# Stick-breaking attention rewritten by summation by parts: reversed scan with its own mask, differenced values, and a shifted-value correction

A Trainium2 kernel in Tile, reviewed for correctness before it was run.

## The reference

~~~python
import math
import jax, jax.numpy as jnp
from jax import lax
import numpy as np
D_MODEL = 1024
BATCH = 1
SEQ = 2048
DEPTH = 1
D_MIX = D_MODEL
CONV_CH = D_MIX // 2
CONV_GROUPS = 8
CONV_WIDTH = 31
SB_HEADS = 8
SB_HEAD_DIM = 64
SB_WIDTH = SB_HEADS * SB_HEAD_DIM
Q_BLOCK = 128
D_FF = int(math.ceil((8 * D_MODEL / 3) / 256) * 256)
IN_COLS = 2 * CONV_CH + 3 * SB_WIDTH
EPS = 1e-6
kernel_name = "hymba_conformer_stickbreaking_sandwich"
def _rmsnorm(x, g):
    xf = x.astype(jnp.float32)
    y = xf * lax.rsqrt(jnp.mean(xf * xf, axis=-1, keepdims=True) + EPS)
    return (y * g.astype(jnp.float32)).astype(x.dtype)
def _layernorm(x, g, b):
    xf = x.astype(jnp.float32)
    mu = jnp.mean(xf, axis=-1, keepdims=True)
    var = jnp.mean(jnp.square(xf - mu), axis=-1, keepdims=True)
    y = (xf - mu) * lax.rsqrt(var + EPS)
    return (y * g.astype(jnp.float32) + b.astype(jnp.float32)).astype(x.dtype)
def _conformer_conv(val, gate, conv_w, conv_b, ln_g, ln_b):
    glu = val * jax.nn.sigmoid(gate)
    padded = jnp.pad(glu, ((0, 0), (CONV_WIDTH - 1, 0), (0, 0)))
    y = lax.conv_general_dilated(
        padded, conv_w.astype(glu.dtype), window_strides=(1,), padding="VALID",
        dimension_numbers=("NWC", "WIO", "NWC"), feature_group_count=CONV_CH)
    y = y + conv_b
    y = _layernorm(y, ln_g, ln_b)
    return jax.nn.silu(y)
def _stick_breaking(q, k, v):
    B, S = q.shape[0], q.shape[1]
    scale = 1.0 / math.sqrt(SB_HEAD_DIM)
    qh = jnp.transpose(q, (0, 2, 1, 3))
    kh = jnp.transpose(k, (0, 2, 1, 3))
    vh = jnp.transpose(v, (0, 2, 1, 3))
    nb = S // Q_BLOCK
    q_blocks = jnp.transpose(qh.reshape(B, SB_HEADS, nb, Q_BLOCK, SB_HEAD_DIM), (2, 0, 1, 3, 4))
    starts = jnp.arange(nb, dtype=jnp.int32) * Q_BLOCK
    key_pos = jnp.arange(S, dtype=jnp.int32)
    def one_block(args):
        qb, t0 = args
        z = jnp.einsum("bhqd,bhkd->bhqk", qb, kh,
                       preferred_element_type=jnp.float32) * scale
        q_pos = t0 + jnp.arange(Q_BLOCK, dtype=jnp.int32)
        mask = key_pos[None, :] < q_pos[:, None]
        log_beta = jax.nn.log_sigmoid(z)
        log_1m_beta = jnp.where(mask, jax.nn.log_sigmoid(-z), 0.0)
        between = lax.cumsum(log_1m_beta, axis=3, reverse=True) - log_1m_beta
        attn = jnp.where(mask, jnp.exp(log_beta + between), 0.0)
        return jnp.einsum("bhqk,bhkd->bhqd", attn.astype(vh.dtype), vh)
    out = lax.map(one_block, (q_blocks, starts))
    out = jnp.transpose(out, (1, 0, 3, 2, 4))
    return out.reshape(B, S, SB_HEADS, SB_HEAD_DIM)
def setup_inputs(seed: int = 0) -> dict:
    key = jax.random.key(seed)
    ks = jax.random.split(key, 16)
    nrm = jax.random.normal
    def gain(k, shape):
        return 1.0 + 0.05 * nrm(k, shape, jnp.float32)
    return {
        "x": nrm(ks[0], (BATCH, SEQ, D_MODEL), jnp.float32),
        "g_pre_mix": gain(ks[1], (DEPTH, D_MODEL)),
        "w_in": nrm(ks[2], (DEPTH, D_MODEL, IN_COLS), jnp.float32) * D_MODEL ** -0.5,
        "conv_w": nrm(ks[3], (DEPTH, CONV_WIDTH, 1, CONV_CH), jnp.float32) * CONV_WIDTH ** -0.5,
        "conv_b": 0.02 * nrm(ks[4], (DEPTH, CONV_CH), jnp.float32),
        "conv_ln_g": gain(ks[5], (DEPTH, CONV_CH)),
        "conv_ln_b": 0.02 * nrm(ks[6], (DEPTH, CONV_CH), jnp.float32),
        "attn_norm_g": gain(ks[7], (DEPTH, SB_HEADS, SB_HEAD_DIM)),
        "w_out": nrm(ks[8], (DEPTH, D_MIX, D_MODEL), jnp.float32) * D_MIX ** -0.5,
        "g_post_mix": gain(ks[9], (DEPTH, D_MODEL)),
        "g_pre_ffn": gain(ks[10], (DEPTH, D_MODEL)),
        "w_gate": nrm(ks[11], (DEPTH, D_MODEL, D_FF), jnp.float32) * D_MODEL ** -0.5,
        "w_up": nrm(ks[12], (DEPTH, D_MODEL, D_FF), jnp.float32) * D_MODEL ** -0.5,
        "w_down": nrm(ks[13], (DEPTH, D_FF, D_MODEL), jnp.float32) * D_FF ** -0.5,
        "g_post_ffn": gain(ks[14], (DEPTH, D_MODEL)),
    }
def reference(x, g_pre_mix, w_in, conv_w, conv_b, conv_ln_g, conv_ln_b, attn_norm_g,
              w_out, g_post_mix, g_pre_ffn, w_gate, w_up, w_down, g_post_ffn):
    B, S, _ = x.shape
    h = x
    for l in range(DEPTH):
        a = _rmsnorm(h, g_pre_mix[l])
        u = jnp.einsum("bsd,dc->bsc", a, w_in[l])
        c_val = u[..., :CONV_CH]
        c_gate = u[..., CONV_CH:2 * CONV_CH]
        qkv = u[..., 2 * CONV_CH:].reshape(B, S, 3, SB_HEADS, SB_HEAD_DIM)
        conv_out = _conformer_conv(c_val, c_gate, conv_w[l], conv_b[l], conv_ln_g[l], conv_ln_b[l])
        attn_out = _stick_breaking(qkv[:, :, 0], qkv[:, :, 1], qkv[:, :, 2])
        attn_out = _rmsnorm(attn_out, attn_norm_g[l]).reshape(B, S, SB_WIDTH)
        mixed = jnp.concatenate([conv_out, attn_out], axis=-1)
        y = jnp.einsum("bsc,cd->bsd", mixed, w_out[l])
        h = h + _rmsnorm(y, g_post_mix[l])
        f_in = _rmsnorm(h, g_pre_ffn[l])
        gt = jnp.einsum("bsd,df->bsf", f_in, w_gate[l])
        up = jnp.einsum("bsd,df->bsf", f_in, w_up[l])
        f = jnp.einsum("bsf,fd->bsd", jax.nn.silu(gt) * up, w_down[l])
        h = h + _rmsnorm(f, g_post_ffn[l])
    return h
_drawn_inputs = setup_inputs
def setup_inputs(seed=0):
    import zlib
    import numpy as np
    out = dict(_drawn_inputs(seed))
    spreads = {}
    factors = {'conv_b': 3.474, 'conv_ln_b': 6.38}
    for name, (base, spread) in spreads.items():
        noise = np.random.default_rng([zlib.crc32(name.encode()), seed]).standard_normal(out[name].shape)
        drawn = base * np.exp(spread * noise) if base else spread * noise
        out[name] = __import__('jax').numpy.asarray(drawn.astype(out[name].dtype))
    for name, factor in factors.items():
        out[name] = (out[name] * factor).astype(out[name].dtype)
    return out
~~~

## The kernel before

This version passed the check below.

Parts that the change does not touch are left out, as marked.

~~~python
from contextlib import ExitStack
import heapq
from itertools import cycle
import concourse.bass as bass
import concourse.tile as tile
from concourse import mybir
from concourse.masks import make_identity
from concourse._compat import with_exitstack
F32 = mybir.dt.float32
F32R = mybir.dt.float32r
BF16 = mybir.dt.bfloat16
AF = mybir.ActivationFunctionType
ALU = mybir.AluOpType
AX = mybir.AxisListType
PSUM = bass.MemoryType.PSUM
DRAM = bass.MemoryType.DRAM
P = 128
S = 2048
D = 1024
KT = D // P
CH = 512
CB = CH // P
NH = 8
DH = 64
FF = 2816
NF = FF // P
G = 512
NG = S // G
TT = G // P
CW = 31
PAD = CW - 1
EPS = 1e-6
NEG = -1e30
NOM = 4
NA = 6
PLAN = (
    ("prep", 0, 6, ("scaled", 0, 0, 0)),
    ("in", 0, 110, ("stats", 1, 8, 1), ("turned", 1, 15, 1)),
    ("prep", 1, 6),
    ("in", 1, 110, ("stats", 2, 14, 1)),
    ("mixc", 0, 0),
    ("outc", 0, 22),
    ("mixa", 0, 0),
    ("outa", 0, 22, ("turned", 2, 0, 1)),
# ... lines 45 to 64 left out
ATTN = ((46, 0.0), (850, 1.0))
TAPS = ((30, 0.0), (130, 0.168), (170, 0.25), (280, 0.418), (320, 0.5), (460, 0.668), (500, 0.75), (800, 0.918), (860, 1.0))
SUMS = ((330, 0.0), (900, 1.0))
# ... lines 68 to 72 left out
LAG = 4
TAPLAG = 8
FOLD = 3
BACK = 5
class Side:
    def __init__(self, gen, scale=1.0, makes=()):
        self.gen = gen
        self.makes = set(makes)
        self.scale = scale
        self.pos = 0.0
        self.wait = None
        self.over = False
    def step(self):
        if self.over or (self.wait is not None and not self.wait()):
            return False
# ... lines 88 to 95 left out
        else:
            self.pos += r * self.scale
        return True
    def reach(self, pos):
        while self.pos < pos and self.step():
            pass
def beside(main, total, sides):
    starts = [sd.pos for sd, _ in sides]
    now = 0.0
    for r in main:
        if callable(r):
            while not r():
                if not any([sd.step() for sd, _ in sides if r.lacks() & sd.makes]):
                    raise RuntimeError("nothing can go on")
            continue
# ... lines 111 to 114 left out
RATE, ISSUE, AHEAD, LAND = 350.0, 450.0, 700.0, 5000.0
LINK = {("DVE", "PE"): 57, ("PE", "Activation"): 70, ("Activation", "DVE"): 33, ("Activation", "PE"): 54,
# ... lines 117 to 119 left out
HOP = 60.0
FLIGHT = 8
ROUNDS = 12
OVER = (("attn", "late"), ("mixed", "ffnt"), ("psum", "fpsum"))
# ... lines 124 to 128 left out
def width(a):
    n = 1
    for _, c in a.ap[1:]:
        n *= int(c)
    return n
def box(a):
    t = a.bass_ap.tensor
    size = size_of(a.dtype)
    dims = [(int(s), int(n)) for s, n in a.ap]
    row = size_of(t.dtype)
    for n in list(t.shape)[1:]:
        row *= int(n)
    p0, f0 = divmod(int(a.bass_ap.offset), row // size)
    cur = [(f0, f0 + 1)]
    for s, n in sorted((d for d in dims[1:] if d[1] > 1), key=lambda d: abs(d[0])):
        step = abs(s)
        w = cur[-1][1] - cur[0][0]
        back = s * (n - 1) if s < 0 else 0
        low = [(x + back, y + back) for x, y in cur]
        if step <= w * 2 and len(cur) == 1 or n * len(cur) > 16:
            cur = [(low[0][0], low[-1][1] + step * (n - 1))]
        else:
            cur = [(x + step * k, y + step * k) for k in range(n) for x, y in low]
    return p0, p0 + dims[0][1], [(x * size, y * size) for x, y in cur]
def meet(a, b):
# ... lines 154 to 157 left out
def cost(i, kind, eng, ins, outs):
# ... lines 159 to 186 left out
    if kind == "InstTensorTensor":
        b = 426 + 148 * n if n < 16 else (2.0 if "mult" in str(i.op) else 2.36) * n + 125
    else:
        b = 172 if n == 1 else 280
    return b, b + 65
class Op:
    def __init__(self, n, ins, eng, dma, busy, late, size):
        self.n, self.ins, self.eng, self.dma = n, ins, eng, dma
        self.busy, self.late, self.size = busy, late, size
        self.after, self.behind, self.tiles = set(), set(), set()
class Graph:
    def __init__(self, insts):
        self.ops, self.root, self.order, self.users = [], {}, {}, {}
        seen = {}
        for i in insts:
# ... lines 202 to 206 left out
            eng, dma = str(i.engine).split(".")[-1], kind == "InstDMACopy"
            busy, late = (ISSUE, 0) if dma else cost(i, kind, eng, ins, outs)
            o = Op(len(self.ops), i, eng, dma, busy, late, width(outs[0]) * int(outs[0].ap[0][1]) * 4)
            uses = [(a.bass_ap.tensor, box(a), place(a), w) for aps, w in ((ins, False), (outs, True)) for a in aps
                    if hasattr(a.bass_ap.tensor, "tag_meta")]
            for t, b, sp, w in uses:
                if sp != bass.MemoryType.DRAM and t.name not in o.tiles:
                    o.tiles.add(t.name)
                    self.users.setdefault(t.name, []).append(o.n)
# ... lines 216 to 219 left out
                for old, lst in ((True, writes), (False, reads if w else ())):
                    for q, c, wrote in lst:
                        if sp == bass.MemoryType.PSUM or meet(b, c):
                            same = q.eng == eng and not q.dma
                            (o.behind if same and (eng == "PE" or not (old and wrote)) else o.after).add(q.n)
# ... lines 225 to 263 left out
    def forward(self, ops, prio, slots=True):
# ... lines 265 to 311 left out
        while ev:
# ... lines 313 to 336 left out
            while look:
# ... lines 338 to 342 left out
                while ready[e]:
# ... lines 344 to 359 left out
                    else:
                        stop[n] = t + o.late
                    heapq.heappush(ev, (busy[e], 1, n, tuple(iss[n])))
                    for lag, then in fin[n].items():
                        heapq.heappush(ev, (stop[n] + lag, 2, n, tuple(then)))
                    if slots:
                        heapq.heappush(ev, (stop[n] + HOP, 3, n, ()))
                    break
                for h in held:
# ... lines 369 to 371 left out
    def backward(self, start, stop, came):
        N = len(self.ops)
        rev = [Op(N - 1 - o.n, None, o.eng, o.dma, o.busy, o.late, o.size) for o in self.ops]
        for o in self.ops:
            for p in o.after:
# ... lines 377 to 395 left out
ONLY = mybir.DependencyInfo(mybir.DependencyClass.NoSync, mybir.DependencyReason.SCHED_ONLY)
HELD = mybir.DependencyInfo(mybir.DependencyClass.Sync, mybir.DependencyReason.ANTI)
def in_order(tc, g, later):
    prev = {}
    for o in sorted(g.ops, key=lambda o: g.start[o.n]):
        if o.eng in prev:
            tc.add_manual_dep(o.ins, prev[o.eng].ins.name, ONLY)
        prev[o.eng] = o
    ends = {}
    for tag, names in g.order.items():
# ... lines 406 to 410 left out
    for i in later:
        for a in i.outs:
# ... lines 413 to 415 left out
            for e, m in ends[t.tag].items():
                tc.add_manual_dep(i, g.ops[m].ins.name, ONLY if e == str(i.engine).split(".")[-1] else HELD)
@with_exitstack
def layer_kernel(ctx: ExitStack, tc: tile.TileContext, x, xT, g_pre_mix, w_in, conv_w, conv_b, ln_g, ln_b,
                 attn_g, w_out, g_post_mix, g_pre_ffn, w_gate, w_up, w_down, g_post_ffn, out):
    nc = tc.nc
    cp = ctx.enter_context(tc.tile_pool(name="consts", bufs=1))
    dp = ctx.enter_context(tc.tile_pool(name="scratch", bufs=1, space=DRAM))
    cc = ctx.enter_context(tc.tile_pool(name="mixconsts", bufs=1))
    sp = ctx.enter_context(tc.tile_pool(name="small", bufs=2))
    wp = ctx.enter_context(tc.tile_pool(name="weights", bufs=2))
    rp = ctx.enter_context(tc.tile_pool(name="rows", bufs=3))
    mm = ctx.enter_context(tc.tile_pool(name="mm", bufs=2, space=PSUM))
    idr = cp.tile([P, P], F32R, name="idr")
    id32 = idr.bitcast(F32)
    nhalf = cp.tile([P, 8], F32, name="nhalf")
    nc.gpsimd.memset(nhalf, -0.5)
    rstd1 = cp.tile([P, S // P], F32, name="rstd1")
    rstd2 = cp.tile([P, S // P], F32, name="rstd2")
    hd = [dp.tile([P, D], F32, name=f"hd{t}") for t in range(S // P)]
    waiting = []
    def const(pool, name, src, shape):
        t = pool.tile(shape, F32, name=name)
# ... lines 439 to 445 left out
    def bank(name):
        return mm.tile([P, G], F32, tag="mm", name=name)
    def ev(name, dt=F32, n=G):
        return rp.tile([P, n], dt, tag="ev", name=name, bufs=4)
    def row(name):
        return rp.tile([P, D], F32, tag="row", name=name, bufs=4)
    def gain(src):
        t = rp.tile([P, D], F32, tag="gain", name="gain", bufs=1)
        nc.sync.dma_start(t, src.partition_broadcast(P))
        return t
    def rstd_of(dst, ss, n, tag="ms", bufs=4):
        w = dst.shape[-1]
        m = sp.tile([P, 8], F32, tag=tag, name=tag, bufs=bufs)
        nc.gpsimd.tensor_scalar(m[:, 0:w], ss, 1.0 / n, EPS, ALU.mult, ALU.add)
        nc.gpsimd.tensor_tensor(dst, m[:, 0:w], nhalf[:, 0:w], ALU.pow)
    def rms_of(dst, src, junk=None):
        ss = sp.tile([P, 1], F32, tag="ss", name="ss", bufs=4)
        nc.scalar.activation(ev("junk", BF16, D) if junk is None else junk, src, AF.Square, accum_out=ss)
        rstd_of(dst, ss, D)
    kept = {}
    def load_w(w):
        src, n = w
        H = wp.tile([P, D], F32R, tag="wH", name="wH", bufs=3)
        L = wp.tile([P, D], F32R, tag="wL", name="wL", bufs=3)
        key = id(src), n
        raw = wp.tile([P, D], F32, tag="raw", name="raw")
        nc.sync.dma_start(raw, src[n])
        nc.scalar.activation(H, raw, AF.Copy)
        if key in kept:
            nc.sync.dma_start(L.bitcast(F32), kept[key])
            return H, L
        nc.gpsimd.tensor_tensor(L, raw, H.bitcast(F32), ALU.subtract)
        kept[key] = dp.tile([P, D], F32, name=f"wL_{len(kept)}")
        nc.sync.dma_start(kept[key], L.bitcast(F32))
        return H, L
    def half_w(w):
        src, n = w
        r = wp.tile([P, D], F32, tag="raw", name="raw")
        H = wp.tile([P, D], F32R, tag="wH", name="wH", bufs=3)
        L = wp.tile([P, D], F32R, tag="wL", name="wL", bufs=3)
        nc.sync.dma_start(r[:, 0:G], src[n][:, G:2 * G])
        nc.scalar.activation(H[:, 0:G], r[:, 0:G], AF.Copy)
        nc.gpsimd.tensor_tensor(L[:, 0:G], r[:, 0:G], H[:, 0:G].bitcast(F32), ALU.subtract)
        return H, L
    class Weights:
# ... lines 491 to 501 left out
    def split(ps, H, L):
        nc.scalar.activation(H, ps, AF.Copy)
        nc.vector.tensor_tensor(L, ps, H.bitcast(F32), ALU.subtract)
    def dense(pss, WH, WL, aH, aL):
        for k in range(KT):
            kc = slice(k * P, (k + 1) * P)
            for t, ps in enumerate(pss):
                nc.tensor.matmul(ps, WL[:, kc], aH[t](k), start=k == 0, stop=False)
# ... lines 510 to 513 left out
    def to_col(rows, k, Hs, Ls, g, banks=bank):
# ... lines 515 to 517 left out
        H = Hs[k // 4][:, k % 4, :]
        nc.scalar.activation(H, ps, AF.Copy, scale=g[:, k:k + 1])
        nc.vector.scalar_tensor_tensor(Ls[k // 4][:, k % 4, :], ps, g[:, k:k + 1], H.bitcast(F32), ALU.mult,
                                       ALU.subtract)
    A = ExitStack()
    M = ExitStack()
    edge = ctx.enter_context(tc.tile_pool(name="edge", bufs=1, side="right"))
    nc.gpsimd.memset(edge.tile([P, 56], F32, name="edge"), 0.0)
    cm = M.enter_context(tc.tile_pool(name="mixed", bufs=1, side="right"))
    xp = ctx.enter_context(tc.tile_pool(name="acts", bufs=1))
    C = ExitStack()
    fup = C.enter_context(tc.tile_pool(name="sums", bufs=1))
    vp = C.enter_context(tc.tile_pool(name="conv", bufs=1))
    ap = A.enter_context(tc.tile_pool(name="attn", bufs=2))
    pp = A.enter_context(tc.tile_pool(name="psum", bufs=2, space=PSUM))
    cw = const(cc, "cw", conv_w, [P, CB, CW])
    small4 = cc.tile([P, 4, CB], F32, name="small4")
    cb_, ag, lng, lnb = (small4[:, i, :] for i in range(4))
    waiting += [(cb_, conv_b), (ag, attn_g)]
    waiting += [(v, w.rearrange("(c p) -> p c", p=P)) for v, w in ((lng, ln_g), (lnb, ln_b))]
    gpf = const(cc, "gpf", g_pre_ffn, [P, KT])
    ident = ev("ident")[:, 0:P]
    make_identity(nc, ident)
    nc.vector.tensor_copy(idr, ident)
    msk = cc.tile([P, P], F32, name="msk")
    nc.gpsimd.memset(msk, NEG)
    nc.gpsimd.affine_select(msk, msk, pattern=[[1, P]], compare_op=ALU.is_ge, fill=0.0, base=0,
                            channel_multiplier=-1)
    one = cc.tile([P, 1], F32, name="one")
    nc.gpsimd.memset(one, 1.0)
    gl = []
    for c in range(CB):
        t = vp.tile([P, PAD + G], F32, name=f"glu{c}")
        nc.gpsimd.memset(t[:, 0:PAD], 0.0)
        gl.append(t)
    qd = {}
    kd = {}
    vd = {}
    for g in range(NG):
        for h in range(NH):
            qd[h, g] = dp.tile([2, DH, G], F32R, name=f"qd{h}_{g}")
            kd[h, g] = dp.tile([P, G], F32R, name=f"kd{h}_{g}")
        for p in range(CB):
            vd[p, g] = dp.tile([P, 2, G], F32R, name=f"vd{p}_{g}")
    done = set()
    class need:
        def __init__(self, *what):
            self.what = what
# ... lines 566 to 571 left out
    def scaled(T):
        r = row("xrow")
        nc.sync.dma_start(r, x[T * P:(T + 1) * P, :])
        rs = sp.tile([P, 1], F32, tag="rs", name="rs", bufs=4)
        rms_of(rs, r)
        nc.vector.tensor_scalar(r, r, rs, None, ALU.mult)
        rows[T] = r
    rbs = {}
# ... lines 580 to 584 left out
    def turned(T):
        g, kp = divmod(T, TT)
        if kp == 0:
            assert need(*[("stats", g * TT + t) for t in range(TT)])()
            ps = bank("tps")
            for t in range(TT):
                q = g * TT + t
                nc.tensor.transpose(ps[:, t * P:(t + 1) * P], rstd1[:, q:q + 1].to_broadcast([P, P]), id32)
            rb = fup.tile([P, G], F32, tag="rb", name="rb")
            nc.scalar.activation(rb, ps, AF.Copy)
# ... lines 595 to 597 left out
        for i in range(2):
            nc.gpsimd.tensor_tensor(r[:, i, :], r[:, i, :], rbs[g], ALU.mult)
        rows["x", T] = r
    def hscaled(T):
        assert ("h", T) in done
        r = row("hrow")
        nc.sync.dma_start(r, hd[T])
        nc.vector.tensor_scalar(r, r, rstd2[:, T:T + 1], None, ALU.mult)
        rows["h", T] = r
    def cols(rs, tiles, g, banks=bank):
# ... lines 608 to 610 left out
    def prep(g):
        xs[g] = xtiles()
        if g == 0:
            idle = cycle(("z", "at"))
            yield from cols([rows[t] for t in range(TT)], xs[g], gpm,
                            lambda name: pp.tile([P, G], F32, tag=next(idle), name=name))
            return
        Hs, Ls = xs[g]
        for k in range(KT):
            r = rows["x", g * TT + k // 2][:, k % 2, :]
            H = Hs[k // 4][:, k % 4, :]
            nc.scalar.activation(H, r, AF.Copy, scale=gpm[:, k:k + 1])
            nc.vector.scalar_tensor_tensor(Ls[k // 4][:, k % 4, :], r, gpm[:, k:k + 1], H.bitcast(F32), ALU.mult,
                                           ALU.subtract)
            yield 1
    def xtiles():
        Hs, Ls = [], []
        for hf in range(2):
            H = xp.tile([P, 4, G], F32R, tag="xH", name="xH", bufs=2)
            L = xp.tile([P, 4, G], F32R, tag="xL", name="xL", bufs=2)
            Hs.append(H)
            Ls.append(L)
        return Hs, Ls
    base = {"val": 0, "gate": CB, "q": 2 * CB, "k": 3 * CB, "v": 4 * CB}
    def inproj(g, order):
        Hs, Ls = xs[g]
        aH = [lambda k: Hs[k // 4][:, k % 4, :]]
        aL = [lambda k: Ls[k // 4][:, k % 4, :]]
        wts = Weights([(w_in, base[kind] + c) for kind, c in order])
        sg = None
        later = None
        for kind, c in order:
            ps = bank("inps")
            dense([ps], *wts.next(), aH, aL)
            if later is not None:
                later()
                later = None
            if kind == "gate":
                sg = ev("sg")
                nc.scalar.activation(sg, ps, AF.Sigmoid)
            elif kind == "val":
                if g > 0:
                    yield need(("taps", g - 1, c))
                    nc.gpsimd.tensor_copy(gl[c][:, 0:PAD], gl[c][:, G:G + PAD])
                nc.vector.tensor_tensor(gl[c][:, PAD:PAD + G], ps, sg, ALU.mult)
            elif kind == "v":
                vs = ev("vs")
                nc.scalar.activation(vs, ps, AF.Copy)
                def later(c=c, vs=vs):
                    pt = bank("vps").rearrange("p (t h d) -> p t h d", t=TT, h=2)
                    for t in range(TT):
                        nc.tensor.transpose(pt[:, t, :, :].rearrange("p h d -> p (h d)"), vs[:, t * P:(t + 1) * P],
                                            id32)
                    for h in range(2):
                        vt = ev("vt", F32R)
                        v4 = vt.rearrange("p (t l d) -> p t l d", t=TT, l=2)
                        split(pt[:, :, h, :], v4[:, :, 0, :], v4[:, :, 1, :])
                        nc.sync.dma_start(vd[c, g][:, h, :].bitcast(F32), vt.bitcast(F32))
                    done.add(("v", g, c))
            else:
                H = ev("qkH", F32R)
                L = ev("qkL", F32R)
                split(ps, H, L)
                for h in range(2):
                    hp = slice(h * DH, (h + 1) * DH)
                    if kind == "q":
                        dsts = (qd[2 * c + h, g][0], qd[2 * c + h, g][1])
                    else:
                        dsts = (kd[2 * c + h, g][0:DH, :], kd[2 * c + h, g][DH:P, :])
                    nc.sync.dma_start(dsts[0].bitcast(F32), H[hp, :].bitcast(F32))
                    nc.sync.dma_start(dsts[1].bitcast(F32), L[hp, :].bitcast(F32))
            if kind != "v":
                done.add((kind, g, c))
            yield 1
        if later is not None:
            later()
    conv = {}
    def taps(g):
        acc = conv[g] = vp.tile([P, CB, G], F32, tag="acc", name="acc", bufs=2)
        for c in range(CB):
            yield need(("val", g, c))
            a = pp.tile([P, G], F32, tag="cv", name="cv", bufs=1)
            nc.vector.tensor_scalar(a, gl[c][:, 0:G], cw[:, c, 0:1], cb_[:, c:c + 1], ALU.mult, ALU.add)
            yield 1
            for k in range(1, CW):
                to = acc[:, c, :] if k == CW - 1 else a
                nc.vector.scalar_tensor_tensor(to, gl[c][:, k:k + G], cw[:, c, k:k + 1], a, ALU.mult, ALU.add)
                yield 1
            done.add(("taps", g, c))
# ... lines 700 to 702 left out
    def convnorm(g, acc):
        for t in range(TT):
            ts_ = slice(t * P, (t + 1) * P)
            ps = pp.tile([P, G], F32, tag="cv", name="lps", bufs=1).rearrange("p (c t) -> p c t", c=CB)
            for c in range(CB):
                nc.tensor.transpose(ps[:, c, :], acc[:, c, ts_], id32)
            y = acc[:, :, ts_]
            nc.scalar.activation(y, ps, AF.Copy)
            st = sp.tile([P, 6], F32, tag="st", name="st")
            nc.vector.bn_stats(st, ps.rearrange("p c t -> p (c t)"))
            mv = sp.tile([P, 3], F32, tag="mv", name="mv")
            nc.vector.bn_aggr(mv[:, 0:2], st)
            rstd_of(mv[:, 2:3], mv[:, 1:2], 1, "msc", 2)
            nc.vector.tensor_scalar(y, y, mv[:, 0:1], mv[:, 2:3], ALU.subtract, ALU.mult)
            for _ in range(LAG // 2):
                yield 3
        for c in range(CB):
            ps = pp.tile([P, G], F32, tag="cv", name="cps", bufs=1)
            for t in range(TT):
                nc.tensor.transpose(ps[:, t * P:(t + 1) * P], acc[:, c, t * P:(t + 1) * P], id32)
            s = ev("silu")
            nc.scalar.activation(s, ps, AF.Sigmoid, scale=lng[:, c:c + 1], bias=lnb[:, c:c + 1])
            nc.scalar.activation(acc[:, c, :], ps, AF.Identity, scale=lng[:, c:c + 1], bias=lnb[:, c:c + 1])
            nc.gpsimd.tensor_tensor(acc[:, c, :], acc[:, c, :], s, ALU.mult)
            for _ in range(LAG // 2):
                yield 3
        done.add(("conv", g))
    mc = {}
    def xtile():
        return [xp.tile([P, 4, G], F32R, tag=tag, name=tag, bufs=2) for tag in ("xH", "xL")]
    def mixed(g, part, tiles=xtile):
        yield need(("attn" if part else "conv", g))
        H, L = mc[g, part] = tiles()
        ms = [ma[g, p] if part else conv[g][:, p, :] for p in range(CB)]
        for k in range(CB):
            nc.scalar.activation(H[:, k, :], ms[k], AF.Copy)
            nc.vector.tensor_tensor(L[:, k, :], ms[k], H[:, k, :].bitcast(F32), ALU.subtract)
        if part:
            done.add(("mix", g))
        yield 1
    ma = {}
    def attn(g):
        heads = {}
        def begin(h):
            QH = ap.tile([P, G], F32R, tag="QH", name="QH")
            QL = ap.tile([P, G], F32R, tag="QL", name="QL")
            for i in range(2):
                hp = slice(i * DH, (i + 1) * DH)
                nc.sync.dma_start(QH[hp, :].bitcast(F32), qd[h, g][0].bitcast(F32))
                nc.sync.dma_start(QL[hp, :].bitcast(F32), qd[h, g][1].bitcast(F32))
            return dict(QH=QH, QL=QL, prev=[one] * TT, o=None)
        def fetch(h, c):
            K = ap.tile([P, G], F32R, tag="K", name="K")
            V = ap.tile([P, G], F32R, tag="V", name="V")
            nc.sync.dma_start(K.bitcast(F32), kd[h, c].bitcast(F32))
            nc.sync.dma_start(V.bitcast(F32), vd[h // 2, c][:, h % 2, :].bitcast(F32))
            return dict(h=h, c=c, K=K, V=V, A=[])
        def scores(u, j):
            hd_ = heads[u["h"]]
            diag = u["c"] == g
            w = (j + 1) * P if diag else G
            K = u["K"]
            z = pp.tile([P, G], F32, tag="z", name="z")
            late = g == NG - 1 and u["h"] >= NH // 2
            js = slice(j * P, (j + 1) * P)
            nc.tensor.matmul(z[:, 0:w], hd_["QL"][:, js], K[:, 0:w], start=True, stop=False)
            nc.tensor.matmul(z[:, 0:w], hd_["QH"][:, js], K[:, 0:w], start=False, stop=True)
            if diag:
                nc.vector.tensor_tensor(z[:, w - P:w], z[:, w - P:w], msk, ALU.add)
            om = ap.tile([P, G + 9], F32, tag="om", name="om", bufs=NOM)
            nc.gpsimd.tensor_copy(om[:, G:G + 1], hd_["prev"][j])
            nc.scalar.activation(om[:, G - w:G], z[:, 0:w], AF.Sigmoid, scale=-0.125)
            a = ap.tile([P, G], F32, tag="A", name="A", bufs=NA)
            nc.scalar.activation(a[:, 0:w], z[:, 0:w], AF.Sigmoid, scale=0.125)
            r = om[:, G - w:G + 1][:, ::-1]
            nc.vector.tensor_tensor_scan(r, r, (one if late else z[:, 0:1]).to_broadcast([P, w + 1]), one, ALU.mult, ALU.bypass)
            nc.gpsimd.tensor_tensor(a[:, 0:w], a[:, 0:w], om[:, G - w + 1:G + 1], ALU.mult)
            pv = sp.tile([P, 1], F32, tag="pv", name="pv", bufs=8)
            nc.gpsimd.tensor_copy(pv, om[:, G - w:G - w + 1])
            hd_["prev"][j] = pv
            u["A"].append(a)
            return w
        def values(u, b):
            hd_ = heads[u["h"]]
            diag = u["c"] == g
            if hd_["o"] is None:
                hd_["o"] = pp.tile([P, G], F32, tag="o", name="o", bufs=1)
            o = hd_["o"]
            q0 = b * P if diag else 0
            pt = pp.tile([P, G], F32, tag="at", name="at")
            for j in range(q0 // P, TT):
                nc.tensor.transpose(pt[:, j * P:(j + 1) * P], u["A"][j][:, b * P:(b + 1) * P], id32)
            TH = ap.tile([P, G], F32R, tag="TH", name="TH")
            TL = ap.tile([P, G], F32R, tag="TL", name="TL")
# ... lines 797 to 802 left out
        def fold_halves(h):
            p = h // 2
            if h % 2 == 0:
                ot = ap.tile([P, TT, 2, DH], F32, tag="ot", name="ot", bufs=1)
                pair[p] = ot
            ot = pair[p]
            oT = heads[h]["oT"]
            pf = pp.tile([P, TT, 2, DH], F32, tag="at", name="pf")
            for j in range(TT):
                nc.tensor.transpose(pf[:, j, :, :].rearrange("p l d -> p (l d)"), oT[:, j * P:(j + 1) * P], id32)
            nc.vector.tensor_reduce(ot[:, :, h % 2, :], pf.rearrange("p t l d -> p t d l"), AX.X, ALU.add)
            if h % 2 == 1:
                o3 = ot.rearrange("p t h d -> p (t h) d")
                sq = ap.tile([P, 2 * TT, DH], F32, tag="oT", name="sq", bufs=1)
                nc.scalar.activation(sq, o3, AF.Square)
                ss = sp.tile([P, 2, 8], F32, tag="ss8", name="ss8")
                nc.vector.tensor_reduce(ss[:, 0, :], sq, AX.X, ALU.add)
                rstd_of(ss[:, 1, :], ss[:, 0, :], DH, "msa")
                nc.vector.tensor_tensor(o3, o3, ss[:, 1, :].unsqueeze(2).to_broadcast([P, 2 * TT, DH]), ALU.mult)
        def back(h):
            p = h // 2
            ot = pair[p]
            pt = pp.tile([P, G], F32, tag="at", name="po")
            for j in range(TT):
                nc.tensor.transpose(pt[:, j * P:(j + 1) * P], ot[:, j, :, :].rearrange("p h d -> p (h d)"), id32)
            m = cm.tile([P, G], F32, tag=f"ma{p}", name="ma", bufs=2)
            nc.scalar.activation(m, pt, AF.Copy, scale=ag[:, p:p + 1])
            ma[g, p] = m
        units = [(h, c) for h in range(NH) for c in range(g, -1, -1)]
        last = None
        later = []
        for n in range(len(units) + 1):
            u = None
# ... lines 836 to 841 left out
            for i in range(TT):
# ... lines 843 to 845 left out
                if last is not None:
                    w += values(last, i)
                later = [(k - 1, fn, a) for k, fn, a in later]
                while later and later[0][0] <= 0:
                    _, fn, a = later.pop(0)
                    if fn is back and g > 1:
                        yield need(("mix", g - 2))
                    fn(a)
                yield w
            if last is not None and last["c"] == 0:
                h = last["h"]
                oT = ap.tile([P, G], F32, tag="oT", name="oT", bufs=1)
                nc.scalar.activation(oT, heads[h]["o"], AF.Copy)
                heads[h]["oT"] = oT
                later.append((FOLD, fold_halves, h))
                if h % 2:
                    later.append((BACK, back, h))
            last = u
        for _, fn, a in later:
            if fn is back and g > 1:
                yield need(("mix", g - 2))
            fn(a)
        done.add(("attn", g))
    ys = {}
    def outproj(g, part):
        H, L = mc[g, part]
        if not part:
            ys[g] = big()
        wts = Weights([(w_out, CB * e + 2 * part + i) for e in range(2) for i in range(2)])
        for e in range(2):
            es = slice(e * G, (e + 1) * G)
            ws = [wts.next() for _ in range(2)]
            for t in range(TT):
                us = slice(t * P, (t + 1) * P)
                ps = bank("ops")
                for k in range(CB):
                    WH, WL = (m[:, k % 2 * G:(k % 2 + 1) * G] for m in ws[k // 2])
                    nc.tensor.matmul(ps, L[:, k, us], WH, start=k == 0, stop=False)
                    nc.tensor.matmul(ps, H[:, k, us], WH, start=False, stop=False)
                    nc.tensor.matmul(ps, H[:, k, us], WL, start=False, stop=k == CB - 1)
                y = ys[g][t][:, es]
                if part:
# ... lines 888 to 894 left out
    def big():
        t = [cm.tile([P, 2, D], F32, tag="big", name="big", bufs=2) for _ in range(2)]
# ... lines 897 to 901 left out
    def residual_parts(T, r, junk=None, keep=False):
# ... lines 903 to 907 left out
        rs = sp.tile([P, 1], F32, tag="rs", name="rs", bufs=4)
        rms_of(rs, y, junk)
        yield
        nc.vector.scalar_tensor_tensor(y, y, rs, gpo[-1], ALU.mult, ALU.mult)
        for e in range(2):
            es = slice(e * G, (e + 1) * G)
            nc.gpsimd.tensor_tensor(y[:, es], y[:, es], r[:, es], ALU.add)
        yield
        nc.sync.dma_start(hd[T], y)
# ... lines 917 to 919 left out
        if keep:
            nc.scalar.activation(y, y, AF.Copy, scale=rstd2[:, T:T + 1])
            rows["h", T] = y
        yield
    HF = NF // 2
    add, sub, mult = ALU.add, ALU.subtract, ALU.mult
    W = (w_gate, w_up)
    def two(t):
# ... lines 928 to 935 left out
    def store(t, *key, eng=nc.sync):
        stored[key] = dp.tile([P, *t.shape[1:]], F32, name="_".join(str(k) for k in key))
        eng.dma_start(stored[key], t)
    def part(t, k, n, *key, eng=nc.sync):
        if key not in stored:
            stored[key] = dp.tile([P, n, G], F32, name="_".join(str(k) for k in key))
# ... lines 942 to 950 left out
    def c11(g):
        Hs, Ls = fx[g]
        t = cm.tile([P, 2, D], F32, tag="big", name="c11", bufs=2)
        cs = cycle([t[:, i // 2, i % 2 * G:(i % 2 + 1) * G] for i in range(4)])
        wts = Weights([(w, j) for j in range(HF) for w in W], 1)
        for j in range(HF):
            ws = [wts.next() for _ in W]
            pss = [bank("c11") for _ in W]
            for hf in range(2):
                for i, ((WH, WL), ps) in enumerate(zip(ws, pss)):
                    for k in range(4):
                        kc = slice((4 * hf + k) * P, (4 * hf + k + 1) * P)
                        for a, b, last in ((WL, Hs, False), (WH, Hs, False), (WH, Ls, k == 3)):
                            matmul(ps, a[:, kc], b[hf][:, k, :], start=hf == k == 0 and a is WL, stop=last)
# ... lines 965 to 968 left out
    def sums_split(HL, k, t, eng=nc.gpsimd):
        H, L = (m[:, k, :] for m in HL)
        nc.scalar.activation(H, t, AF.Copy)
        eng.tensor_tensor(L, t, f32(H), sub)
    def sum_in(g, n, H, L, eng=nc.vector):
        for k in range(4):
            t = ev("sumin")
            nc.sync.dma_start(t, stored["B", g, n][:, k, :])
            sums_split((H, L), k, t, eng)
    def p4(g):
        Hs, Ls = ([xp.tile([P, 4, G], F32R, tag=tag, name=tag, bufs=2)] for tag in ("xH", "xL"))
        sum_in(g, 4, Hs[0], Ls[0])
        wts = Weights([(w, j + HF) for j in range(HF) for w in W], load=half_w)
        for j in range(HF):
            for i in range(2):
                WH, WL = wts.next()
                ps = bank("p4")
                for k in range(4):
                    kc = slice(k * P, (k + 1) * P)
                    for a, b, last in ((WL, Hs, False), (WH, Hs, False), (WH, Ls, k == 3)):
                        matmul(ps, a[:, kc], b[0][:, k, :], start=k == 0 and a is WL, stop=last)
                c = ev("p4")
                nc.scalar.activation(c, ps, AF.Copy)
                store(c, "p4", g, i, j, eng=nc.scalar)
                yield 1
    def sums():
        def piece(w, j, e):
            t = fup.tile([P, G], F32, tag="sum", name="sum", bufs=3)
            nc.sync.dma_start(t, w[j][:, e * G:(e + 1) * G])
            return t
        late = []
        def combine(c, a, b, op, *key):
            nc.gpsimd.tensor_tensor(c, a, b, op)
            late.append((c, *key))
        def flush(n):
            while len(late) > n:
                t, kind, *key, m = late.pop(0)
                if kind == "S":
                    ns = (6, 7) if m in (6, 7) else (5, 3)
# ... lines 1008 to 1025 left out
    def input_sums(g, k, tmp, banks=bank, t4=None):
# ... lines 1027 to 1031 left out
        def piece(k, i):
            t = ev("piece")
            nc.sync.dma_start(t, stored["fx", g, k, i])
            return t
# ... lines 1036 to 1043 left out
        b11, b21 = piece(k, 0), piece(k, 1)
        nc.scalar.activation(b22, p22, AF.Copy, scale=hi)
        yield
        nc.vector.scalar_tensor_tensor(t1, p12, lo, b11, mult, sub)
# ... lines 1048 to 1062 left out
    def tprep(T):
        g, k = divmod(T, TT)
        if k == 0:
            t = cm.tile([P, 2, D], F32, tag="big", name="tmp", bufs=2)
# ... lines 1067 to 1121 left out
    with ExitStack() as E:
        ep = E.enter_context(tc.tile_pool(name="late", bufs=1, reuse_waits="tile"))
        fb = E.enter_context(tc.tile_pool(name="fpsum", bufs=6, space=PSUM, reuse_waits="tile"))
        def gu(name):
            return fb.tile([P, G], F32, tag="gu", name=name)
        def operand(*slots, dt=F32R):
            return [pool.tile([P, 4, G], dt, tag=tag, name=f"{tag}_", bufs=2 if pool is xp else 1)
# ... lines 1129 to 1140 left out
        acc3, more = (vp.tile([P, CB, G], F32, tag="acc", name="accf", bufs=2) for _ in range(2))
# ... lines 1142 to 1144 left out
        free += [fup.tile([P, G], F32, tag="rb", name="rbf")]
        free += [fup.tile([P, G], F32, tag="sum", name="sumf", bufs=3) for _ in range(3)]
# ... lines 1147 to 1160 left out
        def weights(g, i, j, A):
# ... lines 1162 to 1169 left out
            for ns in ((6, 7), (5, 3)):
                r = wp.tile([P, D], F32, tag="raw", name="raw") if ns[0] == 6 else row("raw2")
# ... lines 1172 to 1174 left out
            if "p4" not in A:
                H, L = A[4] = two(rp.tile([P, D], F32R, tag="row", name="a22h", bufs=4))
                nc.scalar.activation(H, ra[:, 0:G], AF.Copy)
                A["L"] = lambda H=H, L=L: dve(L, ra[:, 0:G], f32(H), sub)
            for r, ns in raws:
                H = wp.tile([P, D], F32R, tag="wH", name="wH", bufs=3)
                L = wp.tile([P, D], F32R, tag="wL", name="wL", bufs=3)
# ... lines 1182 to 1217 left out
        B = {0: {}, NG - 2: {}}
        def five(early, todo):
            NB = len(blocks)
# ... lines 1221 to 1306 left out
        R = []
# ... lines 1308 to 1336 left out
        def steps():
# ... lines 1338 to 1343 left out
            t = rp.tile([P, D], F32, tag="gain", name="tmp", bufs=1)
# ... lines 1345 to 1349 left out
            R.append(ctx.enter_context(tc.tile_pool(name="ffnt", bufs=1, side="right", reuse_waits="tile")))
# ... lines 1351 to 1370 left out
        def fetch(g, n, j):
# ... lines 1372 to 1379 left out
            WH, WL, UH, UL = (next(r) for r in (wHr, wLr, uHr, uLr))
# ... lines 1381 to 1386 left out
        def squares(T, c, t, eng=nc.gpsimd):
            g, q = T // (2 * TT), T % (2 * TT)
            if g not in ss:
                ss[g] = sp.tile([P, 2, 8], F32, tag="ss8", name="ss")
            nc.scalar.activation(junk, t, AF.Square, scale=D ** -0.5, accum_out=ss[g][:, c, q:q + 1])
            eng.tensor_tensor(t, t, gm[:, c * G:(c + 1) * G], mult)
        def scale_of(T, c):
            if c:
                return scales.pop(T)
            ms = sp.tile([P, 1], F32, tag="msa", name="msf", bufs=4)
            g, q = T // (2 * TT), T % (2 * TT)
            nc.gpsimd.tensor_scalar(ms, ss[g][:, 0, q:q + 1], ss[g][:, 1, q:q + 1], EPS, add, add)
            rs = sp.tile([P, 1], F32, tag="rs", name="rs", bufs=4)
# ... lines 1400 to 1412 left out
        LASTJ = 3
# ... lines 1414 to 1419 left out
        def slot(i, t, ps):
            g, n, j = slots[i]
            WH, WL, UH, UL = got[i]
# ... lines 1423 to 1426 left out
        for i, (g, n, j) in enumerate(slots):
            TA, TB = g * TT, (g + 1) * TT
# ... lines 1429 to 1505 left out
def kernel(**inputs):
# ... lines 1507 to 1513 left out
    for name, a in _layout(inputs):
        a = _np.ascontiguousarray(a)
        arrays[f"in_{name}_dram"] = a
        args.append(nc.dram_tensor(f"in_{name}_dram", a.shape, _mybir.dt.from_np(a.dtype), kind="ExternalInput").ap())
    args.append(nc.dram_tensor("out_0_dram", (S, D), _mybir.dt.float32, kind="ExternalOutput").ap())
# ... lines 1519 to 1523 left out
~~~

## The change

The attention weight is the difference of two neighbouring suffix products, so the weighted sum of values is rewritten as the previous token's value plus the suffix products times `v[k-1] - v[k]`. This removes the second sigmoid, the multiply by beta, the additive mask and the carry copies from each score block. The input projection now stores differenced values for the matmuls and the raw values, shifted by one column, in DRAM scratch. A one-hot tile inside the diagonal scan starts each row's product at its last allowed key, and the shifted values are added to each head's output.

~~~diff
--- before.py
+++ after.py
@@ -29,11 +29,9 @@
 TT = G // P
 CW = 31
 PAD = CW - 1
 EPS = 1e-6
-NEG = -1e30
-NOM = 4
-NA = 6
+NOM = 8
 PLAN = (
     ("prep", 0, 6, ("scaled", 0, 0, 0)),
     ("in", 0, 110, ("stats", 1, 8, 1), ("turned", 1, 15, 1)),
     ("prep", 1, 6),
@@ -538,12 +536,14 @@
     gpf = const(cc, "gpf", g_pre_ffn, [P, KT])
     ident = ev("ident")[:, 0:P]
     make_identity(nc, ident)
     nc.vector.tensor_copy(idr, ident)
-    msk = cc.tile([P, P], F32, name="msk")
-    nc.gpsimd.memset(msk, NEG)
-    nc.gpsimd.affine_select(msk, msk, pattern=[[1, P]], compare_op=ALU.is_ge, fill=0.0, base=0,
+    lower = ap.tile([P, G], F32, name="lower", bufs=1)
+    nc.gpsimd.memset(lower, 0.0)
+    nc.gpsimd.affine_select(lower, lower, pattern=[[1, G]], compare_op=ALU.not_equal, fill=1.0, base=P + 1 - G,
                             channel_multiplier=-1)
+    vlast = cc.tile([P, 48], F32, name="vlast")
+    nc.gpsimd.memset(vlast, 0.0)
     one = cc.tile([P, 1], F32, name="one")
     nc.gpsimd.memset(one, 1.0)
     gl = []
     for c in range(CB):
@@ -552,8 +552,9 @@
         gl.append(t)
     qd = {}
     kd = {}
     vd = {}
+    vsd = [dp.tile([P, S + 1], F32, name=f"vs{c}") for c in range(CB)]
     for g in range(NG):
         for h in range(NH):
             qd[h, g] = dp.tile([2, DH, G], F32R, name=f"qd{h}_{g}")
             kd[h, g] = dp.tile([P, G], F32R, name=f"kd{h}_{g}")
@@ -655,9 +656,14 @@
                 nc.vector.tensor_tensor(gl[c][:, PAD:PAD + G], ps, sg, ALU.mult)
             elif kind == "v":
                 vs = ev("vs")
                 nc.scalar.activation(vs, ps, AF.Copy)
-                def later(c=c, vs=vs):
+                nc.sync.dma_start(vsd[c][:, g * G + 1:(g + 1) * G + 1], vs)
+                step = ev("step")
+                nc.gpsimd.tensor_tensor(step[:, 1:G], vs[:, 0:G - 1], vs[:, 1:G], ALU.subtract)
+                nc.gpsimd.tensor_tensor(step[:, 0:1], vlast[:, c:c + 1], vs[:, 0:1], ALU.subtract)
+                nc.gpsimd.tensor_copy(vlast[:, c:c + 1], vs[:, G - 1:G])
+                def later(c=c, vs=step):
                     pt = bank("vps").rearrange("p (t h d) -> p t h d", t=TT, h=2)
                     for t in range(TT):
                         nc.tensor.transpose(pt[:, t, :, :].rearrange("p h d -> p (h d)"), vs[:, t * P:(t + 1) * P],
                                             id32)
@@ -749,9 +755,9 @@
             for i in range(2):
                 hp = slice(i * DH, (i + 1) * DH)
                 nc.sync.dma_start(QH[hp, :].bitcast(F32), qd[h, g][0].bitcast(F32))
                 nc.sync.dma_start(QL[hp, :].bitcast(F32), qd[h, g][1].bitcast(F32))
-            return dict(QH=QH, QL=QL, prev=[one] * TT, o=None)
+            return dict(QH=QH, QL=QL, prev=[lower[:, 0:1]] * TT, o=None)
         def fetch(h, c):
             K = ap.tile([P, G], F32R, tag="K", name="K")
             V = ap.tile([P, G], F32R, tag="V", name="V")
             nc.sync.dma_start(K.bitcast(F32), kd[h, c].bitcast(F32))
@@ -766,22 +772,21 @@
             late = g == NG - 1 and u["h"] >= NH // 2
             js = slice(j * P, (j + 1) * P)
             nc.tensor.matmul(z[:, 0:w], hd_["QL"][:, js], K[:, 0:w], start=True, stop=False)
             nc.tensor.matmul(z[:, 0:w], hd_["QH"][:, js], K[:, 0:w], start=False, stop=True)
+            om = ap.tile([P, G], F32, tag="om", name="om", bufs=NOM)
+            nc.scalar.activation(om[:, 0:w], z[:, 0:w], AF.Sigmoid, scale=-0.125)
+            r = om[:, 0:w][:, ::-1]
             if diag:
-                nc.vector.tensor_tensor(z[:, w - P:w], z[:, w - P:w], msk, ALU.add)
-            om = ap.tile([P, G + 9], F32, tag="om", name="om", bufs=NOM)
-            nc.gpsimd.tensor_copy(om[:, G:G + 1], hd_["prev"][j])
-            nc.scalar.activation(om[:, G - w:G], z[:, 0:w], AF.Sigmoid, scale=-0.125)
-            a = ap.tile([P, G], F32, tag="A", name="A", bufs=NA)
-            nc.scalar.activation(a[:, 0:w], z[:, 0:w], AF.Sigmoid, scale=0.125)
-            r = om[:, G - w:G + 1][:, ::-1]
-            nc.vector.tensor_tensor_scan(r, r, (one if late else z[:, 0:1]).to_broadcast([P, w + 1]), one, ALU.mult, ALU.bypass)
-            nc.gpsimd.tensor_tensor(a[:, 0:w], a[:, 0:w], om[:, G - w + 1:G + 1], ALU.mult)
-            pv = sp.tile([P, 1], F32, tag="pv", name="pv", bufs=8)
-            nc.gpsimd.tensor_copy(pv, om[:, G - w:G - w + 1])
-            hd_["prev"][j] = pv
-            u["A"].append(a)
+                nc.vector.tensor_tensor_scan(r, lower[:, G - w:G][:, ::-1], r, hd_["prev"][j], ALU.add, ALU.mult)
+            else:
+                nc.vector.tensor_tensor_scan(r, r, (one if late else z[:, 0:1]).to_broadcast([P, w]), hd_["prev"][j],
+                                             ALU.mult, ALU.bypass)
+            hd_["prev"][j] = om[:, 0:1]
+            if w == P and g:
+                hd_["prev"][j] = sp.tile([P, 1], F32, tag="pv", name="pv", bufs=2)
+                nc.gpsimd.tensor_tensor(hd_["prev"][j], om[:, 0:1], lower[:, G - P - 1:G - P], ALU.add)
+            u["A"].append(om)
             return w
         def values(u, b):
             hd_ = heads[u["h"]]
             diag = u["c"] == g
@@ -855,8 +860,16 @@
             if last is not None and last["c"] == 0:
                 h = last["h"]
                 oT = ap.tile([P, G], F32, tag="oT", name="oT", bufs=1)
                 nc.scalar.activation(oT, heads[h]["o"], AF.Copy)
+                if h % 2 == 0:
+                    vsh = ap.tile([P, G], F32, tag="vsh", name="vsh", bufs=1)
+                    n = int(g == 0)
+                    if n:
+                        nc.gpsimd.memset(vsh[:, 0:n], 0.0)
+                    nc.sync.dma_start(vsh[:, n:G], vsd[h // 2][:, g * G + n:(g + 1) * G])
+                hp = slice(h % 2 * DH, (h % 2 + 1) * DH)
+                nc.gpsimd.tensor_tensor(oT[hp, :], oT[hp, :], vsh[hp, :], ALU.add)
                 heads[h]["oT"] = oT
                 later.append((FOLD, fold_halves, h))
                 if h % 2:
                     later.append((BACK, back, h))
~~~

## The check

The check is the build for the chip, then a run in the instruction-level simulator with its race detector on. The run must end, and the outputs must be finite and agree with the reference within bounds. The ways it can end:

A. it passes
B. a data race: two accesses to the same memory (SBUF, PSUM or DRAM) that nothing orders, a PSUM bank conflict among them
C. a semaphore race: a wait that different increments can meet, or an increment or clear that is not ordered with a wait and can change what the wait sees
D. deadlock or hang: instructions wait on each other for ever, whether the build finds the cycle, the simulator stops, or the run times out
E. NaN or inf turns up in an output or on the way
F. wrong values: finite, but they differ from the reference by more than the check allows
G. a read of memory that was never written or still holds another tile's data, or an access out of bounds
H. the build refuses the kernel: no space, an operand or instruction that the hardware rules do not allow, or a check of the builder such as low-precision accumulation
I. the chip stops the program with an error

## The review, before the run

**Algebra.** With R_k the product of `om` from k to q-1, the weight is R_{k+1} - R_k. The sum becomes v_{q-1} + Σ R_k (v_{k-1} - v_k), with v_{-1} = 0. `step[:, 1:G]` holds `vs[:, 0:G-1]` minus `vs[:, 1:G]`. Column 0 uses `vlast`, zeroed at setup and refreshed only after it is read. Chunks are projected in ascending order, so the boundary term is right.

**Mask.** `affine_select` keeps 0 where f - p - 383 ≠ 0, so the single 1 in row p sits at f = p + 383. In the slice `lower[:, G - w:G]`, that is k = p + jP - 1 = q - 1. The old scan (`mult`, `bypass`) fixes the form as (data0 op0 state) op1 data1, so the new state is (lower + state)·om.
- It stays 0 for k ≥ q, equals om at q-1, and is the suffix product below that.
- The initial value, `lower[:, 0:1]`, is zero in every row.
- For j = 0, p = 0 the 1 falls at column 383, outside 384..511, so the row ends at 0. The next chunk needs 1, and `lower[:, G - P - 1:G - P]` is column 383, which adds it to row 0 only.
- For g = 0 no later chunk exists, and query 0 gives 0 + 0 as the reference does.

**`om` slots, NOM = 8.** Each unit makes four tiles. Tile (u, j) is read by its own scan, by `values(u, ·)` one unit later, and by scan (u+1, j) through `om[:, 0:1]`, or in that scan's place by the add into `pv`. Slot reuse comes at (u+2, j), traced after all of these, so four plus four fit. `pv` has one tile per head, read in the next unit; two slots suffice. Columns past w are unwritten, but diagonal `values` reads block b only for j ≥ b.

**`vsd`.** Writes cover columns gG+1..(g+1)G, and the last ends at 2048 in a tile of 2049 columns. The read covers gG..(g+1)G-1. Column 0 is never written; for g = 0 the read starts at 1 and a memset fills `vsh[:, 0:1]`. `done.add(("v", g, c))` comes after the write is traced, and the scratch tile carries the dependency.

**`vsh` and `oT`.** `oT` rows are (half, d), and `fold_halves` sums the halves. Even heads add rows 0–63 and odd heads rows 64–127. Each set matches that head's channels, and each value is added once. `vsh` lives across the pair, and its single slot frees after the odd head's add. Reusing `n` inside the loop is harmless, since nothing visible reads it before the next trip.

**`ev` slots.** `vs` and `step` coexist briefly; then only `step` waits for `later()`, as `vs` did before. Four slots remain enough in the visible code.

**Space.** Attention `om` and `A` took about 20.7 KB per partition; `om`, `lower` and `vsh` take 20,480 bytes. `msk` leaves and `vlast` is 192 bytes. Nothing grows past its old end.

**Operands.** The diagonal scan has two SBUF inputs and a pointer scalar, all starting at partition 0, so the Vector engine page's rule on mixed quadrants is not touched. The off-diagonal scan still has at most one PSUM input. GpSimd touches only SBUF.

**Numerics.** R lies in [0, 1], and step is of order one and still split into two F32R parts. Cancellation costs about 1e-7 absolute. A small first-row beta raises the relative error before the norm only to about 1e-5.

**Least trust.** The kernel's own `Graph` fixes engine orders through manual edges. `vsd` is written in parts, with some reads possibly traced before later writes. If the builder's DRAM overlap test were coarser than `box`, a reversed pair on the sync queue could form a cycle. The visible `box` is column-precise, and `vd` already uses column halves. Disjoint writers on two engines into one tile, as in `vsh`, already occurred in the old `om`.

A 0.74, B 0.03, C 0.01, D 0.09, E 0.01, F 0.05, G 0.03, H 0.03, I 0.01

Forecast: A

## The result

The version passed the check. It also gave the right result on a Trainium2 chip.

## Which parts matter

Each of these was run through the same check:

- the change without its part at lines 659 to 659 (from `def later(c=c, vs=vs):`) of the kernel before: produced NaN or inf ("NonfiniteError: vs0_146 has 65408 nan elements, 100%")

## Why

The version passed the check and gave the right result on the chip. Everything below that goes beyond this is read from the code. One run with a part left out is shown.

**Shifted values in `vsd`.** That run took out the whole block that replaces `def later(c=c, vs=vs):`, and `nc.sync.dma_start(vsd[c][:, g * G + 1:(g + 1) * G + 1], vs)` went with it. It ended with "vs0_146 has 65408 nan elements, 100%".

The count is 128 × 511. That is exactly the read `vsd[h // 2][:, g * G + n:(g + 1) * G]` for g = 0 and n = 1. The removed DMA is therefore what fills those bytes. In the full version, `done.add(("v", g, c))` follows the traced write, and Tile tracks the scratch tile as a dependency.

Column q of `vsd` holds v[q-1]. Column 0 is never written. The start at `n = int(g == 0)` together with `nc.gpsimd.memset(vsh[:, 0:n], 0.0)` avoids it. Starting at 0 for g = 0 would read unwritten DRAM (not run).

**Slots of `om`.** `hd_["prev"][j] = om[:, 0:1]` makes the next unit's scan read the previous unit's tile, and `values` reads the same tile one unit late. Four tiles of the unit being valued plus four of the unit being scored make eight, and `NOM = 8` provides them.

The old value of 4 would close a cycle inside a head. The sigmoid that first writes the next unit's first `om` is the waiter (right after the diagonal it is the second `om`, since the first carry is in `pv`), and it comes earlier in the code. The scan that still has to read the old tile's column comes after it and needs that sigmoid's output (not run). The old code could use 4 because it copied the carry into `pv` and multiplied the products into a separate `a`.

**One-hot mask.** The 1 in row p of `lower` stands at column p + 383. In `lower[:, G - w:G]` this is k = p + jP − 1, which is q − 1. The scan computes (lower + state)·om, so entries at or after the query are exactly 0 and the product starts at the last allowed key.

For j = 0 and p = 0 the 1 falls outside the slice. `lower[:, G - P - 1:G - P]` is column 383, which holds a 1 in row 0 only, and the add restores the carry of 1 for the next chunk. Without that add, every first query of groups 1 to 3 would keep zero suffix products and return just v[q-1] (not run). The condition `and g` is right because group 0 has no later chunk.

**Unwritten columns.** `om` is written only in `0:w`. On the diagonal, `values` takes block b only for j ≥ b, and w = (j + 1)·P covers it.

**Differences across groups.** `step[:, 0:1]` reads `vlast` before the `tensor_copy` refreshes it, and Tile keeps that order. Swapping the two lines would make column 0 equal v[511] − v[0] of the same chunk (not run).

**Adding to `oT`.** Even heads use partitions 0–63 and odd heads 64–127, in both `oT` and `vsh`. `fold_halves` sums the two halves, so each channel receives the shifted value once.

**What stays open.** The run without the block stopped at the first read of `vs0`, so it does not test `step`, `vlast`, the mask or the slot count on their own. No run measures the margin left after the cancellation in v[q-1] + Σ R·(v[k-1] − v[k]).

## On a chip

The Trainium skill's page "VectorE: DVE Perf Modes" reports a stale read: a `[P, 1]` result used as the next Vector instruction's scalar operand with no semaphore between them. The scans here pass `om[:, 0:1]` on as a scalar operand, with three other scans between in the code's order, and rest on Tile's waits; the chip run shown gave the right result, which covers that run and not every timing.

## The review in hindsight

The forecast of A was right. The deciding steps were the counts with real numbers: the 1 at "f = p + 383" mapped to k = q − 1 and to the carry of row 0, reuse of `om` "at (u+2, j)", and the bounds of `vsd`. The left-out run confirms the g = 0 read among the last of these, since 65408 is 128 × 511, the read "starts at 1" that the review worked out.

Two places are thinner. The numerics paragraph gives "about 1e-7 absolute" and "about 1e-5" as estimates, and no shown run measures either. The slot paragraph shows that eight fit but does not say that the old four would close a cycle through the carry, which is a reason the constant had to change.

The place named for least trust, "If the builder's DRAM overlap test were coarser than `box`", was a fair open point. The build and run closed it for this kernel, without showing how fine that test is.

## What to carry to other kernels

When a copied carry becomes a view of the tile that produced it, count again how long that tile lives. Such a carry, if the next trip reads it only after first writing the tile that would take its slot, needs more slots than one trip has tiles, or that first write can wait on its own scan. When a buffer is stored shifted by one, check both ends: which columns the writes never reach, and which trip would read them. The NaN count of a run with the writer removed can be divided out and compared with the shapes of the reads, to help find which read touches them.
